# A change to a kernel

A Trainium2 kernel in Tile. Each change is traced through the code before it is run; then its result is given, and at the end why.

## The inputs

From the reference program:

~~~python
D_MODEL = 1024
BATCH = 1
SEQ = 1024
DEPTH = 1
DEC_BATCH = 8
DEC_SEQ = 8
PAST_LEN = 4096
PAGE_SIZE = 128
HEAD_DIM = 64
ATTN_W = D_MODEL // 2
CONV_W = D_MODEL // 4
POOL_W = D_MODEL - ATTN_W - CONV_W
MIX_W = ATTN_W + CONV_W + POOL_W
N_Q_HEADS = ATTN_W // HEAD_DIM
N_KV_HEADS = 2
Q_PER_KV = N_Q_HEADS // N_KV_HEADS
KV_W = N_KV_HEADS * HEAD_DIM
N_BRANCH = 3
CONV_HEADS = CONV_W // HEAD_DIM
CONV_K = 3
CONV_BUF = CONV_K - 1
POOL_WINDOWS = (2, 4, 8, 16)
POOL_GROUPS = len(POOL_WINDOWS)
POOL_GW = POOL_W // POOL_GROUPS
POOL_BUF = max(POOL_WINDOWS) - 1
CMP_BLOCK = 32
CMP_STRIDE = 16
SLC_BLOCK = 64
N_SLC = 16
WINDOW = 512
SLC_QBLOCK = 64
WIN_QBLOCK = 128
FFN_HIDDEN = -(-(8 * D_MODEL) // (3 * 256)) * 256
IN_WIDTHS = (ATTN_W,) + (KV_W,) * 6 + (N_Q_HEADS * N_BRANCH,) + (CONV_W,) * 3 + (POOL_W,)
IN_W = sum(IN_WIDTHS)
IN_SPLITS = tuple(np.cumsum(IN_WIDTHS)[:-1].tolist())
EPS = 1e-6
NEG = -1e30
FORCE = 1e4
ATTN_SCALE = HEAD_DIM ** -0.5
~~~

The reference program's inputs, by name, type and shape:

~~~text
x_prompt: float32 [1, 1024, 1024]
x_sample: float32 [8, 8, 1024]
cache_nsa_kv: float32 [1, 320, 128, 4, 2, 64]
state_win_kv: float32 [1, 8, 512, 2, 2, 64]
state_conv: float32 [1, 8, 2, 256]
state_pool: float32 [1, 8, 15, 256]
page_table: int32 [8, 32]
c_prompt: float32 [1, 1024]
c_sample: float32 [8, 1024]
norm_mix: float32 [1, 1024]
norm_ffn: float32 [1, 1024]
w_ada: float32 [1, 1024, 6144]
b_ada: float32 [1, 6144]
w_in: float32 [1, 1024, 2328]
w_out: float32 [1, 1024, 1024]
q_norm: float32 [1, 64]
k_norm: float32 [1, 3, 64]
cmp_pe: float32 [1, 2, 32, 64]
cmp_w1: float32 [1, 2, 2048, 64]
cmp_w2: float32 [1, 2, 64, 64]
conv_w: float32 [1, 3, 256]
conv_bias: float32 [1, 256]
pool_w: float32 [1, 4, 64, 64]
pool_scale: float32 [1, 256]
w_up: float32 [1, 1024, 5632]
w_down: float32 [1, 2816, 1024]
~~~

## The kernel

This version passes the check below. Parts that the changes do not touch are left out, as marked.

~~~python
from contextlib import ExitStack
import concourse.bass as bass
import concourse.tile as tile
from concourse import mybir
from concourse._compat import with_exitstack
F32 = mybir.dt.float32
F32R = mybir.dt.float32r
BF16 = mybir.dt.bfloat16
I32 = mybir.dt.int32
AF = mybir.ActivationFunctionType
OP = mybir.AluOpType
AX = mybir.AxisListType
PSUM = bass.MemoryType.PSUM
DRAM = bass.MemoryType.DRAM
P = 128
D = 1024
KT = D // P
SEQ = 1024
NB = 8
NT = 8
NS = NB * NT
T = SEQ + NS
CHUNKS = [(0, 384), (384, 384), (768, 320)]
HALF = 272
QUARTERS = [(HALF * c, HALF) for c in range(4)]
# ... lines 26 to 32 stand in the diff
AHEAD_W = 3
PAGES = 32
NPOOL = 320
NCMP = 255
NEG = -1e30
FORCE = 1e4
MARGIN = 1.2
AHEAD = 2000
EARLY = 3
PACE = 0.5
LATE_UNITS = 33
PINNED = ("q3",)
EPS = 1e-6
ORDER = ["q0", "q1", "q2", "q3", "ks", "kw", "kc", "vc", "cg0", "ch0", "bg0", "cg1", "ch1", "bg1", "p0", "p1"]
OUT_SHAPES = {
    "yT": (P, KT, T),
    "kcvcT": (P, 2, T),
# ... lines 50 to 57 left out
class Kernel:
    def __init__(self, ctx, tc, ins, outs):
        self.ctx, self.tc, self.nc, self.i, self.o = ctx, tc, tc.nc, ins, outs
        self.ps_ctx = None
        self.t = {"pe": 0.0, "act": 0.0, "dve": 0.0, "pool": 0.0, "dma": 0.0}
        self.table = None
        self.tasks = []
    def use(self, eng, cost, ready=0.0, table=None):
        if table is not None and table != self.table:
            self.table = table
            cost += 1.3
        self.t[eng] = max(self.t[eng], ready) + cost
        return self.t[eng]
    def spawn(self, prio, gen):
        self.tasks.append([prio if callable(prio) else lambda: prio, 0.0, gen])
    def run(self, *tasks):
        for prio, gen in tasks:
            self.spawn(prio, gen)
        while self.tasks:
            now = self.t["pe"]
            task = min((x for x in self.tasks if x[1] + MARGIN <= now), key=lambda x: x[0](), default=None)
            if task is None:
                task = min(self.tasks, key=lambda x: x[1])
                self.t["pe"] = max(now, task[1])
            try:
                task[1] = next(task[2]) or 0.0
            except StopIteration:
                self.tasks.remove(task)
    def hold(self, test):
        n = 0
        while not test():
# ... lines 89 to 93 left out
    def take(self, tag):
        f = self.free[tag]
        f.remove(min(f))
        return self.bank(tag)
    def give(self, tag, t):
        self.free[tag].append(t)
    def bank_of(self, tag):
        while not self.free[tag] or min(self.free[tag]) > self.t["pe"]:
# ... lines 102 to 117 left out
    def tr(self, out, in_, ident=None):
        self.t["pe"] += 0.11 if ident is None else 0.03
        return self.nc.tensor.transpose(out, in_, self.ident if ident is None else ident)
    def together(self, steps):
        last = steps[0]()
        for f in steps[1:]:
            with self.tc.issue_after(last.ins):
                last = f()
    def mm3(self, out, a, b, start, stop, chain=False):
        self.mm(out, a[0], b[0], start, False, chain)
        self.mm(out, a[0], b[1], False, False, chain)
        return self.mm(out, a[1], b[0], False, stop, chain)
    def evac(self, out, in_, n, ready=None):
        r = self.t["pe"] if ready is None else ready
        if max(self.t["act"], r) + 0.06 + n * 0.00083 <= max(self.t["dve"], r) + 0.07 + n * 0.00104:
            self.nc.scalar.activation(out, in_, AF.Copy)
# ... lines 134 to 136 left out
    def combine(self, out, a, b, op, n, ready=0.0, eng=None):
        cost = {"dve": 0.06 + n * 0.00107, "pool": 0.06 + n * 0.0023}
        if eng is None:
            eng = min(cost, key=lambda e: max(self.t[e], ready) + cost[e])
        (self.nc.vector if eng == "dve" else self.nc.gpsimd).tensor_tensor(out, a, b, op=op)
        return self.use(eng, cost[eng], ready) + 0.1
    def split(self, hi, lo, src, n, ready=0.0, eng="dve"):
        self.last_hi = self.nc.scalar.activation(hi, src, AF.Copy)
        r = self.use("act", 0.09 + n * 0.00084, ready)
        return self.combine(lo, src, hi.bitcast(F32), OP.subtract, n, r, eng)
    def bank(self, tag="b"):
        return self.ps.tile([P, 512], F32, name="bank", tag=tag, bufs=self.tags[tag])
    def psum_phase(self, name, tags):
        if self.ps_ctx is not None:
            self.ps_ctx.__exit__(None, None, None)
        self.ps_ctx = self.tc.tile_pool(name=name, bufs=1, space=PSUM, reuse_waits="tile")
        self.ps = self.ps_ctx.__enter__()
        self.tags = tags
        self.free = {k: [0.0] * n for k, n in tags.items()}
    def pool(self, name, side="right", **kw):
        return self.tc.tile_pool(name=name, bufs=1, side=side, reuse_waits="tile", **kw)
    def constants(self):
# ... lines 159 to 161 left out
        self.dram = self.ctx.enter_context(self.tc.tile_pool(name="dram", bufs=1, space=DRAM))
        def load(name, shape, dt=F32):
            t = c.tile(shape, dt, name="c_" + name)
            nc.gpsimd.dma_start(t, i[name])
            return t
        self.pt = c.tile([1, NB * PAGES], I32, name="pt")
        nc.sync.dma_start(self.pt, i["ptab"])
        self.load = load
# ... lines 170 to 185 left out
    def constants2(self):
        nc, c, load = self.nc, self.c, self.load
# ... lines 188 to 196 left out
        self.mod = c.tile([P, 6, KT, 9], F32, name="mod")
        self.s1 = c.tile([P, KT, 9], F32, name="s1")
        self.s2 = c.tile([P, KT, 9], F32, name="s2")
# ... lines 200 to 234 left out
    def constants3(self, c):
# ... lines 236 to 276 left out
        hi = tp.tile([P, 8], F32, name="hi")
# ... lines 278 to 281 left out
        nc.vector.tensor_scalar(hg, hi, 0.0, None, op0=OP.is_ge)
        self.hind = c.tile([P, 8], F32, name="hind")
        nc.vector.scalar_tensor_tensor(self.hind, hi, 7.0, hg, op0=OP.is_le, op1=OP.mult)
# ... lines 285 to 290 left out
    def ada_rounds(self, pool, rs, bufs, eng, tag):
        nc = self.nc
        steps = [(r, kq) for r in rs for kq in range(4)]
        W = {}
        def load(i):
            if i < len(steps):
                r, kq = steps[i]
                W[i] = []
                for g in range(4):
                    t = pool.tile([P, 2, 256], F32, name="wada", bufs=bufs)
                    self.ada_load = eng.dma_start(t, self.i["wada"][r * 4 + g, :, kq * 2:kq * 2 + 2, :])
                    W[i].append(t)
                W[i].append(self.use("dma", 2.9, self.t["pe"]) + 2.5)
            self.ada_loaded = i + 1
# ... lines 305 to 347 left out
        c0, n = CHUNKS[c]
# ... lines 349 to 375 left out
    def modulate(self, c, x, hi, lo, at):
        nc = self.nc
        c0, n = CHUNKS[c]
# ... lines 379 to 383 left out
        if np_ < n:
            r3 = lambda a: a.rearrange("p k (b t) -> p k b t", t=NT)
# ... lines 386 to 423 left out
        acc = yield from self.bank_of("b")
# ... lines 425 to 440 left out
    def gather(self, dst, name, b, p0, n, share=0):
        nc = self.nc
        E = mybir.EngineType
        for eng, et, a, m in ((nc.sync, E.SP, 0, n - share), (nc.gpsimd, E.Pool, n - share, share)):
            if m:
                _, regs = nc.values_load_multi_w_load_instructions(
# ... lines 447 to 456 left out
    def compress(self, pool, batches, ahead):
        nc = self.nc
        last = batches[-1] * 4 + 3 + ahead
# ... lines 460 to 492 left out
        src = uv.rearrange("p v (n g c) -> p v g n c", g=2, c=8)
# ... lines 494 to 504 left out
    def compress_prompt(self, pool):
        nc = self.nc
        yield from self.hold(lambda: self.cmp_done == EARLY)
        raw = self.stream_tile()
        dst = raw.rearrange("p n (v k g c) -> p v g n k c", v=2, k=KT, g=2)
        src = self.kcv[:, :, 0:SEQ].rearrange("p v (n c k q) -> p v q n k c", n=8, c=8, k=KT)
# ... lines 511 to 527 left out
    def compress_post(self, pool, b, vt, pre, r, w=256):
# ... lines 529 to 557 left out
        if b is None:
            self.tr(m[0:w, 256:256 + P], vc)
            nc.vector.tensor_copy(self.vcp, m[0:w, 256:256 + P])
            key, f = self.kcp, lambda a: a
        else:
# ... lines 563 to 566 left out
            key, f = kv[:, :, 0:P], lambda a: a.rearrange("p (h c) -> p h c", h=2)
# ... lines 568 to 579 left out
    def weights(self, pool, srcs, bufs=2, raw_bufs=2, lo_eng="dve"):
        nc = self.nc
        st = {"l": 0, "s": 0, "g": 0, "raw": {}, "hl": {}}
        def load():
            i = st["l"]
            if i < len(srcs):
                t = pool.tile([P, D], F32, name="w_raw", bufs=raw_bufs)
                nc.sync.dma_start(t, srcs[i])
                st["raw"][i] = (t, self.use("dma", 1.45, self.t["pe"]) + 2.0)
                st["l"] += 1
        def split():
            i = st["s"]
            if i < len(srcs):
                if i >= st["l"]:
                    load()
                t, at = st["raw"].pop(i)
                hi = pool.tile([P, D], F32R, name="w_hi", bufs=bufs)
                lo = pool.tile([P, D], F32R, name="w_lo", bufs=bufs)
                r = self.split(hi, lo, t, D, at, lo_eng)
                v = lambda a: a.rearrange("p (k m) -> p k m", m=P)
                st["hl"][i] = (v(hi), v(lo), r)
                st["s"] += 1
        def get():
            i = st["g"]
            if i >= st["s"]:
                split()
            st["g"] += 1
            return st["hl"].pop(i)
        return load, split, get
    def project(self, w, h, ch, n, acc=None, ks=range(KT)):
        acc = self.bank() if acc is None else acc
# ... lines 611 to 621 left out
        hi = pool.tile([P, KT, 280], F32R, name="wt_hi")
        lo = pool.tile([P, KT, 280], F32R, name="wt_lo")
        yield from self.hold(lambda: self.wt_raw)
        for half, (raw, at) in enumerate(self.wt_raw):
# ... lines 626 to 648 left out
    def head_norm(self, pool, out, acc, n, gain, tag="b", done=None):
# ... lines 650 to 703 left out
    def pooling_steps(self, pool, j):
# ... lines 705 to 711 left out
        E = L + NB * 23
# ... lines 713 to 758 left out
                y = pool.tile([P, 384], F32, name="py")
# ... lines 760 to 852 left out
        raw = pool.tile([P, 2, D], F32, name="p_raw")
        for x in range(2):
            nc.sync.dma_start(raw[:, x], self.i["wup"][j, x])
        at = self.use("dma", 2.9, self.t["pe"]) + 2.0
        src = self.up_operands(raw[:, 0], raw[:, 1])
# ... lines 858 to 874 left out
        steps = [(r, k) for r in (2, 4) for k in range(KT)]
        W = {}
        def load(i):
            if i < len(steps):
                r, k = steps[i]
                tiles = []
                for g in range(4):
                    t = pool.tile([P, 2, 256], F32, name="wada", bufs=4)
                    a = r * 4 + 2 * g
                    nc.sync.dma_start(t, self.i["wada"][a:a + 2, :, k, :].rearrange("n p f -> p n f"))
                    tiles.append(t)
                W[i] = tiles, self.use("dma", 2.9, self.t["pe"]) + 5.5
# ... lines 887 to 927 left out
        self.acc = None
# ... lines 929 to 967 left out
        Pt = pool.tile([P, 4, SEQ], F32, name="P", bufs=2)
# ... lines 969 to 1033 left out
        last = tiles[-1][0]
# ... lines 1035 to 1090 left out
    def sample_select(self, pool, p, st):
        nc = self.nc
        part = pool.tile([P, 12, P], F32, name="part", bufs=2)
        nm = pool.tile([P, 12], F32, name="nm", bufs=2)
        den = pool.tile([P, 12], F32, name="den", bufs=2)
        st.update(part=part, nm=nm, den=den)
# ... lines 1097 to 1116 left out
        for j, x in enumerate((8, 10)):
            nc.vector.tensor_tensor_reduce(out=sn[:, j], in0=S2[:, 64 * j:64 * j + 64], in1=self.m_new[:, p],
                                           scale=-1.0, scalar=3e38, op0=OP.add, op1=OP.min, accum_out=nm[:, x:x + 1])
# ... lines 1120 to 1264 left out
    def sample_combine(self, pool, st, p):
        nc = self.nc
        nm, den, part, gr = st["nm"], st["den"], st["part"], st["gr"]
# ... lines 1268 to 1344 left out
    def pair(self, x=None):
        if x is None:
            x, self.pairs = self.pairs % 4, self.pairs + 1
        return self.base.tile([P, 2, HALF], F32, name=f"pair{x}")
# ... lines 1349 to 1352 left out
    def piece(self, pool, src, ready, eng="dve", names=("w_hi", "w_lo"), bufs=9):
        hi = pool.tile([P, 512], F32R, name=names[0], bufs=bufs)
        lo = pool.tile([P, 512], F32R, name=names[1], bufs=bufs)
# ... lines 1356 to 1359 left out
        t = pool.tile([P, D], F32, name="w_raw", bufs=3)
        self.nc.sync.dma_start(t, src)
        return t, self.use("dma", 1.45, self.t["pe"]) + 2.0
    def output_projection(self, wp, pool, nt, x1, opened):
        nc = self.nc
        groups = ((0,), (1,), (2, 3))
        MIX = {(0, 3): 1, (0, 4): 1, (0, 5): 1, (0, 6): 1, (1, 2): 1, (1, 3): 1, (1, 4): 2, (1, 7): 4}
        FETCH = {(1, 0): 2, (1, 1): 2, (1, 3): 1, (1, 4): 1, (1, 5): 2}
        X = {**{(0, m): 1 for m in range(4, 8)}, (1, 5): 1, (1, 6): 1, (1, 7): 2, (2, 0): 2, (2, 1): 2}
        todo = [m for _ in groups for m in range(KT)]
        raw, ws, mx, parts = [], [], self.mix0, {}
        self.mix_hi = None
        def load():
            if todo:
                raw.append(self.weight_load(wp, self.i["wout"][todo.pop(0)]))
        def split():
            if raw:
                t, at = raw.pop(0)
                with self.tc.issue_after(self.mix_hi.ins) if self.mix_hi else ExitStack():
                    ws.append([self.piece(wp, self.halves(t[:, x * 512:x * 512 + 512]), at, None) for x in range(2)])
# ... lines 1380 to 1387 left out
        def mix(n=1):
            for _ in range(n):
                c, k0, t, at = mx.pop(0)
                with self.tc.issue_after(self.w_hi.ins) if c else ExitStack():
                    for k in range(2):
                        hi = pool.tile([P, HALF], F32R, name="mh", bufs=17)
                        lo = pool.tile([P, HALF], F32R, name="ml", bufs=17)
# ... lines 1395 to 1399 left out
        self.w_hi = self.last_hi
# ... lines 1401 to 1403 left out
        for _ in range(4):
# ... lines 1405 to 1413 left out
        for cs in groups:
            ss = {c: nt.tile([P, HALF], F32, name="n_ss", bufs=2) for c in cs}
            for m in range(KT):
                w = ws.pop(0)
                load()
                for c in cs:
# ... lines 1420 to 1422 left out
                    if c == m == 0:
                        for x, y in ((0, 0), (1, 0), (0, 1)):
                            for k in range(KT):
                                done = self.mm(acc[:, :HALF], wk[k][x], parts[c, k][y], x == y == k == 0, y == 1 and k == KT - 1)
                    else:
                        for k in range(KT):
                            done = self.mm3(acc[:, :HALF], wk[k], parts[c, k][:2], k == 0, k == KT - 1)
# ... lines 1430 to 1446 left out
        c0, n = QUARTERS[ch]
# ... lines 1448 to 1474 left out
    def operands(self, pool, nt, p, i, x1, H):
        if p:
            hi, lo = [pool.tile([P, 7, HALF], F32R, name=f"b_{x}{i}") for x in ("hi", "lo")]
            hi, lo = [[a[:, y] for y in range(7)] for a in (hi, lo)]
        else:
            if i == 0:
                self.first = [[pool.tile([P, 4, HALF], F32R, name=f"b_{x}{y}") for x in ("hi", "lo")] for y in range(7)]
            hi, lo = [[self.first[y][x][:, i] for y in range(7)] for x in range(2)]
        at = [self.h2_at[2 * p + c, i + 4 * h] for h in range(2) for c in range(2)]
# ... lines 1484 to 1486 left out
        src = {4: (B21, B11, OP.subtract), 5: (B22,), 2: (B11,), 1: (B11, B22, OP.add), 3: (B12, B22, OP.subtract),
               7: (B21, B22, OP.add), 6: (B11, B12, OP.add)}
# ... lines 1489 to 1498 left out
    def up_operands(self, ra, rb):
        A11, A12 = ra[:, 0:512], ra[:, 512:1024]
        A21, A22 = rb[:, 0:512], rb[:, 512:1024]
        return {4: (A22,), 5: (A11, A12, OP.add), 2: (A21, A22, OP.add), 1: (A11, A22, OP.add), 3: (A11,),
                7: (A12, A22, OP.subtract), 6: (A21, A11, OP.subtract)}
    def unit_weights(self, wp, n, raw, out):
        nc = self.nc
        while n not in raw:
# ... lines 1507 to 1509 left out
                parts = [wp.tile([P, 512], F32R, name=nm, bufs=9) for nm in ("w_hi", "w_lo")]
# ... lines 1511 to 1516 left out
        src = self.up_operands(ra, rb)
        for x in PRODUCTS:
            t, r = src[x][0], max(ta, tb)
            if len(src[x]) == 3:
                t = wp.tile([P, 512], F32, name="w_s", bufs=2)
                r = self.combine(t, *src[x], 512, r)
            out.append(self.piece(wp, t, r))
            yield
    def up(self, fp, j, p, W, H, step):
        nc = self.nc
        bank = {}
        g = self.pair(0 if (j, p) == (0, 1) else p + 2 * (j % 2 == 0))
        t1 = lambda name: fp.tile([P, HALF], F32, name=name, bufs=1)
        for y, x in enumerate(PRODUCTS):
            key = {4: "b", 5: "c", 2: "b", 1: "a", 3: "c", 7: "a", 6: "c"}[x]
            first = key not in bank
            yield max(W[y][2], self.op_at[p] if y == 0 else 0.0)
            if first:
                bank[key] = self.bank()
            acc = bank[key][:, :HALF]
            for i in range(4):
                w = [self.halves(a)[:, i] for a in W[y][:2]]
                self.mm3(acc, w, (H[p, i][0][y], H[p, i][1][y]), first and i == 0, i == 3, not first)
            self.products += 1
            b = bank["b"][:, :HALF]
            r = self.t["pe"]
            dve = lambda o, s, z, op: nc.vector.tensor_tensor(o, s, z, op=op)
            if x == 4:
                m4 = t1("f_m")
                nc.scalar.activation(m4, acc, AF.Copy)
                self.use("act", 0.32, r)
            elif x == 5:
                w5 = m4
                dve(w5, m4, acc, OP.subtract)
                self.use("dve", 0.35, r + 0.3)
            elif x == 1:
# ... lines 1553 to 1555 left out
            elif x == 3:
                s1 = g[:, 1]
                nc.scalar.activation(s1, acc, AF.Silu)
                self.use("act", 0.45, r, table="silu")
                dve(v, v, b, OP.subtract)
                self.use("dve", 0.35, r)
            elif x == 7:
# ... lines 1563 to 1567 left out
                dve(g[:, 0], s0, b, OP.mult)
                self.use("dve", 0.35, r)
            elif x == 6:
                dve(v, acc, v, OP.add)
                r = self.use("dve", 0.35, r)
                nc.gpsimd.tensor_tensor(g[:, 1], s1, v, op=OP.mult)
# ... lines 1574 to 1576 left out
    def down_operands(self, pool, j, p, g, r):
# ... lines 1578 to 1581 left out
        B1, B2 = self.hidden.pop((j & ~1, p)), self.hidden.pop((j | 1, p))
        T = {}
        def form(x, a, b):
            u, v = {5: ("A", 0), 6: ("A", 1), 7: ("C", 0), 4: ("C", 1)}[x]
            if v == 0:
                T[u] = pool.tile([P, 2, HALF], F32, name="f_T", bufs=2)
            T[x] = T[u][:, v]
            self.combine(T[x], a, T[b] if isinstance(b, int) else b, OP.subtract, HALF, r, "pool")
        def parts(src, x0):
            src = T[src] if isinstance(src, str) else src
            n = src.shape[1]
            if j == NH - 1 or j == NH - 2 or j < 2 and p == 0:
                dst = self.g_r[:, p, x0:x0 + n, RAW.index(j // 2)]
                if j == NH - 1 and p:
                    nc.gpsimd.dma_start(dst, src)
                else:
                    self.stores.append((self.steps + 1, dst, src))
                return
            t = self.gs.tile([P, 2, 2, HALF], F32R, name="f_s", bufs=3)
            self.split(t[:, 0:n, 0], t[:, 0:n, 1], src, n * HALF, self.t["pe"], None)
            self.stores.append((self.steps + 1, self.g_d[:, p, x0:x0 + n, j // 2], t[:, 0:n].bitcast(F32)))
        self.forming += [lambda f=f, v=v: f(*v) for f, v in (
            (form, (5, B1[:, 1], B1[:, 0])), (form, (7, B2[:, 1], B1[:, 1])), (parts, (B1[:, 0:1], 0)),
            (form, (6, B2[:, 1], 5)), (form, (4, B2[:, 0], 6)), (parts, (B2, 1)), (parts, ("A", 3)), (parts, ("C", 5)))]
        if j == NH - 1 and p:
            while self.forming:
                self.forming.pop(0)()
            self.store_hidden(self.steps + 2)
    def store_hidden(self, n):
        while self.stores and self.stores[0][0] <= n:
            self.nc.sync.dma_start(*self.stores.pop(0)[1:])
    def ffn(self, wp, fp, H, state, ahead):
# ... lines 1614 to 1616 left out
        for j, p in units:
            if not runs or runs[-1][0] != j:
                runs.append((j, []))
            runs[-1][1].append(p)
        raw = {}
        def load(n):
            if n < len(runs):
                j = runs[n][0]
                raw[n] = j if j < AHEAD_W else tuple(self.weight_load(wp, self.i["wup"][j, x]) for x in range(2))
        load(0)
        W = []
        prep = self.unit_weights(wp, 0, raw, W)
        for _ in range(7):
            next(prep)
        yield W[0][2]
        yield from self.hold(lambda: state["p0"])
        for n, (j, ps) in enumerate(runs):
            nxt = []
            load(n + 1)
            prep = self.unit_weights(wp, n + 1, raw, nxt) if n + 1 < len(runs) else self.down_first
            for z, p in enumerate(ps):
                if p:
                    yield from self.hold(lambda: state["p1"])
                last = z == len(ps) - 1
                def step(y, z=z, last=last, m=len(ps)):
                    self.steps += 1
                    self.store_hidden(self.steps)
                    if self.forming and (not last or j == NH - 1 or y % 3 == 0):
                        self.forming.pop(0)()
                    if not last:
                        if y in (2, 5):
                            next(prep, None)
                    else:
                        next(prep, None)
                        if prep is self.down_first:
                            next(prep, None)
                yield from self.up(fp, j, p, W, H, step)
                if n == len(runs) - 1 and z == 0:
                    state["close"]()
            for _ in prep if n + 1 < len(runs) else ():
                pass
# ... lines 1658 to 1784 stand in the diff
                v = t[:, n3:].rearrange("p (b t) -> p b t", t=NT)
                nc.vector.tensor_tensor(v, v, self.mod[:, 5, m, 1:9][:, :, None].to_broadcast([P, NB, NT]), op=OP.mult)
# ... lines 1787 to 1844 stand in the diff
        self.op_at = {0: 0.0, 1: 0.0}
        self.products = 0
        state = {"p0": False, "p1": False}
        H = {}
        wt_ = self.pool("wts", "left")
        wp = self.wts = wt_.__enter__()
        p0_ = self.pool("p0")
        p0 = p0_.__enter__()
        nt_ = self.pool("nt")
        nt = nt_.__enter__()
        xb_ = [self.pool(f"x1b{i}") for i in range(4)]
        xb = {}
        for i in reversed(range(4)):
            pool = xb_[i].__enter__()
            xb[i] = pool.tile([P, 2, 2, HALF], F32, name="x1b")
        xa_ = self.pool("x1a")
        xa = xa_.__enter__()
# ... lines 1862 to 1867 left out
        x1 = {"load": x_load, "at": lambda c, k: xa[c][:, k] if c < 2 else xb[k % 4][:, c - 2, k // 4]}
# ... lines 1869 to 1872 left out
            xa_.__exit__(None, None, None)
            state["p0"] = True
        self.spawn(0.5, first_pair())
        with self.pool("out", "left") as op:
            yield from self.output_projection(wp, op, nt, x1, None)
        f_ = self.pool("ffn", "left")
        fp = f_.__enter__()
        p1_ = []
        def second_pair():
            yield from self.hold(lambda: self.n2_done >= 4 and state["p0"])
            for i in range(4):
                p1_.append(self.pool(f"p1{i}", "left"))
                pool = p1_[-1].__enter__()
                yield from self.operands(pool, nt, 1, i, x1, H)
                xb_[i].__exit__(None, None, None)
            nt_.__exit__(None, None, None)
            p1_.append(self.pool("gs", "left"))
# ... lines 1890 to 1910 stand in the diff
        for _ in self.down_first:
            pass
        for q in reversed(p1_):
# ... lines 1914 to 1920 stand in the diff
        nc = self.nc
        self.rs = {}
        xs = {}
        def begin(pool, c, x):
            rs = pool.tile([P, 384], F32, name="n_rs", bufs=2)
            xs[c] = self.norm_load(c, x())
            self.spawn(0.4 + 0.1 * c, self.norm_scale(pool, c, rs, *xs[c]))
            self.spawn(0.4 + 0.1 * c, self.modulate(c, xs[c][0], h[c][0], h[c][1], self.h_at[c]))
        with self.pool("norm") as np_:
            with self.pool("ada") as ap:
                self.ada_setup(ap)
                begin(np_, 0, lambda: np_.tile([P, KT, CHUNKS[0][1]], F32, name="x0"))
                ada = self.ada_rounds(ap, (1, 0), 16, nc.sync, "b")
                t = next(ada)
                x1 = self.kv.rearrange("p v t -> p (v t)")[:, 0:KT * CHUNKS[1][1]]
                with self.tc.issue_after(self.ada_load.ins):
                    begin(np_, 1, lambda: x1.rearrange("p (k t) -> p k t", k=KT))
# ... lines 1938 to 1941 left out
            with self.pool("norm2") as n2:
                with self.tc.issue_after(self.ada_load.ins):
                    begin(n2, 2, lambda: n2.tile([P, KT, CHUNKS[2][1]], F32, name="x2"))
# ... lines 1945 to 1947 left out
    def build(self):
        nc = self.nc
        self.ada_at = {}
        self.h_at = [[0.0] * KT for _ in CHUNKS]
# ... lines 1952 to 1958 left out
        self.raw = {}
# ... lines 1960 to 1973 left out
        self.stream = st_.__enter__()
        cp_ = self.pool("cmp", "left")
        self.cp = cp = cp_.__enter__()
        kp_ = self.pool("kv")
        kp = kp_.__enter__()
# ... lines 1979 to 1982 left out
        hp = hp_.__enter__()
        h = [(hp.tile([P, KT, n], F32R, name=f"h_hi{c}"), hp.tile([P, KT, n], F32R, name=f"h_lo{c}"))
             for c, (_, n) in enumerate(CHUNKS)]
# ... lines 1986 to 1998 left out
        with self.pool("att", "left") as ap:
            self.K = [[ap.tile([P, 64 + SEQ], F32R, name=f"k{x}{j}") for x in "hl"] for j in range(2)]
            with ExitStack() as opened:
                self.run((0, self.attention(ap, kp_, opened)), (3, self.sample(opened, cp, range(EARLY, NB))))
# ... lines 2003 to 2007 left out
        self.x1_d = self.dram.tile([P, KT, T], F32, name="x1_d")
        self.g_d = self.dram.tile([P, 2, 7, NH // 2, 2, HALF], F32, name="g_d")
        self.g_r = self.dram.tile([P, 2, 7, 2, HALF], F32, name="g_r")
# ... lines 2011 to 2014 left out
        self.steps = 0
# ... lines 2016 to 2018 left out
def decoder_step(ctx: ExitStack, tc: tile.TileContext, ins, outs):
    Kernel(ctx, tc, ins, outs).build()
def layout(inp):
# ... lines 2022 to 2027 left out
    x = np.concatenate([f["x_prompt"][0], f["x_sample"].reshape(NS, D)], 0)
    d["xT"] = feat(x.T)
    cc = np.concatenate([f["c_prompt"], f["c_sample"], np.zeros((23, D), np.float32)], 0)
# ... lines 2031 to 2040 left out
    kc, vc, ks, vs, kw, vw = [w[:, 512 + P * k:512 + P * k + P] for k in range(6)]
    gates = w[:, 1280:1304]
    bg, cg, ch, pi = [w[:, 1304 + 256 * k:1560 + 256 * k] for k in range(4)]
    tiles += [ks, kw, kc, vc]
    for j in range(2):
        s = slice(P * j, P * j + P)
        tiles += [cg[:, s], ch[:, s], bg[:, s]]
    tiles += [pi[:, :P], pi[:, P:]]
    d["win"] = c(np.stack([feat(t).reshape(P, D) for t in tiles]))
# ... lines 2050 to 2053 left out
    d["wout"] = c(wo.reshape(KT, P, KT, P).transpose(2, 1, 0, 3)).reshape(KT, P, D)
    d["wup"] = c(f["w_up"][0].reshape(KT, P, 2, NH, P).transpose(3, 2, 1, 0, 4)).reshape(NH, 2, P, D)
    d["wdown"] = c(f["w_down"][0].reshape(NH, P, D))
# ... lines 2057 to 2062 left out
        u.append(np.concatenate([w1[kv, o].transpose(1, 2, 0, 3).reshape(P, 8, 64) for o in order], -1))
        pl.append(np.stack([pe[kv, o].transpose(1, 2, 0).reshape(P, 8) for o in (0, 1)], -1))
# ... lines 2065 to 2072 left out
    raw = pool[:, :, 0:2].reshape(NPOOL, 8, 8, 2, 2, 2, 64)
    raw = raw.transpose(0, 3, 6, 4, 2, 5, 1).reshape(NPOOL, P, 256)
# ... lines 2075 to 2113 left out
def kernel(**inputs):
# ... lines 2115 to 2121 left out
    ins = {k: nc.dram_tensor("in_" + k, a.shape, _mybir.dt.from_np(a.dtype), kind="ExternalInput").ap()
# ... lines 2123 to 2129 left out
~~~

## The check

Each version is built for the chip and then run in the instruction-level simulator with its race detector on. The run must end, and the outputs must be finite and agree with the reference within bounds. A version can fail by a data race, a semaphore race, a deadlock, NaN or inf, wrong values, a read of memory that it has not written, or a refusal by the build. The simulator fills memory that was never written with NaN and refuses most reads of bytes that still belong to an earlier tile. Tile gives a tile its slot at its first write; tiles of one tag take their slots in the order in which the code first writes them, while other ready work may be reordered; a deadlock over slots is found when the kernel is built.

## Change 1, to the kernel above

~~~diff
--- before.py
+++ after.py
@@ -26,7 +26,7 @@
 PRODUCTS = (4, 5, 2, 1, 3, 7, 6)
 DOWN = ((1, 2), (3, 4), (5, 6), (7, 8), (0, 9), (10,))
 RAW = (0, 10)
-DOWN_PRODUCTS = (1, 2, 6, 5, 7, 3, 4)
+DOWN_PRODUCTS = (2, 1, 6, 7, 4, 5, 3)
 STORED = {1: 0, 2: 1, 3: 2, 5: 3, 6: 4, 7: 5, 4: 6}
 HID = 2816
 NH = HID // P
@@ -1658,127 +1658,125 @@
             W = nxt
             if n == NH // 2:
                 self.tc.keep_in_program_order(self.nc.sync.dma_start(self.o["winKV"], self.i["swinKV"]))
-    def down_weights(self, group, h, pool, names, bufs, out):
-        nc = self.nc
-        src = self.i["wdown"].rearrange("(k z) p d -> z p k d", z=2)
-        ks, q = group
-        R, at = [], 0.0
-        for z in range(2):
-            t = self.wts.tile([P, D], F32, name="w_raw", bufs=3)
-            v = t[:, :q * 512].rearrange("p (k m) -> p k m", k=q)
-            nc.sync.dma_start(v, src[z][:, ks, h * 512:h * 512 + 512])
-            at = self.use("dma", 0.73 * q, self.t["pe"]) + 2.0
-            R.append(v)
-        yield
-        A11, A21, A12, A22 = [R[z][:, :, 256 * y:256 * y + 256] for z in range(2) for y in range(2)]
-        n = q * 256
-        view = lambda t: t[:, :n].rearrange("p (k m) -> p k m", k=q)
-        def combine(t, a, b, op, r):
-            if t is None:
-                t = view(self.wts.tile([P, 512], F32, name="w_s", bufs=2))
-            return t, self.combine(t, a, b, op, n, r, "pool")
-        s1, r1 = combine(None, A21, A22, OP.add, at)
-        s2, r2 = combine(None, s1, A11, OP.subtract, r1)
-        for x in (1, 2, 6, 5, 4, 7, 3):
-            t, r = {1: (A11, at), 2: (A12, at), 4: (A22, at), 6: (s2, r2)}.get(x, None) or ((s1, r1) if x == 5 else (s3, r3) if x == 7 else (s2, r2))
-            hi = pool().tile([P, 512], F32R, name=names[0], bufs=bufs)
-            lo = pool().tile([P, 512], F32R, name=names[1], bufs=bufs)
-            r = self.split(view(hi), view(lo), t, n, r)
-            out[x] = (hi, lo)
-            if x == 6:
-                _, r2 = combine(s2, A12, s2, OP.subtract, r)
-            elif x == 5:
-                s3, r3 = combine(None, A11, A21, OP.subtract, r)
-            yield
-    def down_tokens(self, pool, steps, out):
-        row = lambda e, p: 0 if (e, p) == (len(DOWN) - 2, 0) else 1 if e == len(DOWN) - 1 else None
-        raw, todo = [], [v for v in steps if row(*v[2:4]) is not None]
-        def load(n):
-            for ks, q, e, p, x in todo[:n]:
-                t = self.dp.tile([P, HALF], F32, name="g_raw", bufs=6)
-                self.nc.sync.dma_start(t, self.g_r[:, p, STORED[x], row(e, p)])
-                raw.append((t, self.use("dma", 0.37, self.t["pe"]) + 2.0))
-            del todo[:n]
-        for ks, q, e, p, x in steps:
-            if (e, p, x) == (len(DOWN) - 3, 1, DOWN_PRODUCTS[-2]):
-                load(6)
-            t = pool.tile([P, 2, 2, HALF], F32R, name="g", bufs=14)
-            if row(e, p) is None:
-                self.nc.sync.dma_start(t.bitcast(F32)[:, :q], self.g_d[:, p, STORED[x], ks])
-            else:
-                src, at = raw.pop(0)
-                if q == 2:
-                    self.nc.sync.dma_start(t.bitcast(F32)[:, 1], self.g_d[:, p, STORED[x], DOWN[e][1]])
-                self.split(t[:, 0, 0], t[:, 0, 1], src, HALF, at, None)
-                load(1)
-            out[e, p, x] = (t[:, :, 0], t[:, :, 1])
-            yield
     def down_gate(self, out, acc, m, c):
         nc = self.nc
         n = min(HALF, SEQ - c * HALF)
-        self.last_gate = nc.vector.scalar_tensor_tensor(out[:, :n], acc[:, :n], self.mod[:, 5, m, 0:1], out[:, :n],
-                                                        op0=OP.mult, op1=OP.add)
+        nc.vector.scalar_tensor_tensor(out[:, :n], acc[:, :n], self.mod[:, 5, m, 0:1], out[:, :n], op0=OP.mult, op1=OP.add)
         if n < HALF:
             nc.vector.tensor_tensor(out[:, n:], out[:, n:], acc[:, n:HALF], op=OP.add)
-        return self.use("dve", 0.35 + (0.1 if n < HALF else 0), self.t["pe"] + 0.1)
-    def down_share(self, acc, m, c):
-        nc = self.nc
+        self.use("dve", 0.35 + (0.1 if n < HALF else 0), self.t["pe"] + 0.1)
+    def down_plan(self):
+        jobs = []
+        groups = [(slice(g[0], g[-1] + 1, max(1, g[-1] - g[0])), len(g)) for g in DOWN]
+        src = self.i["wdown"].rearrange("(k z) p d -> z p k d", z=2)
+        raw, temp = {}, {}
+        self.d_w, self.d_g, self.d_n = {}, {}, 0
+        def load(tag, y, z, e):
+            ks, q = groups[e]
+            if tag == "X":
+                v = self.d_x[:, 2 * e:2 * e + q]
+            else:
+                v = self.wts.tile([P, D], F32, name="w_raw", bufs=3)[:, :q * 512].rearrange("p (k m) -> p k m", k=q)
+            self.nc.sync.dma_start(v, src[z][:, ks, y * 512:y * 512 + 512])
+            raw[tag, e] = v, self.use("dma", 0.73 * q, self.t["pe"]) + 2.0
+        def form(x, e):
+            q = groups[e][1]
+            X = self.d_x[:, 2 * e:2 * e + q] if x != 2 else None
+            if x in (2, 1, 4):
+                v, r = raw[{2: "a", 1: "X", 4: "d"}[x], e]
+            elif x == 7:
+                v, r = X, 0.0
+            else:
+                t, r = raw[{6: "c", 5: "e", 3: "f"}[x], e]
+            for z in range(q):
+                if x in (2, 1, 4, 7):
+                    w = v[:, z]
+                    at = r
+                else:
+                    w = self.wts.tile([P, 512], F32, name="w_s", bufs=2)
+                    at = self.combine(w, t[:, z], X[:, z], OP.subtract if x == 3 else OP.add, 512, r, "pool")
+                k = self.d_n % 16
+                self.d_n += 1
+                pool, names, bufs = (self.wts, ("w_hi", "w_lo"), 9) if k < 9 else (self.dp, ("d_hi", "d_lo"), 7)
+                hi, lo = [pool.tile([P, 512], F32R, name=nm, bufs=bufs) for nm in names]
+                if x == 7:
+                    self.nc.scalar.activation(hi, w, AF.Copy, scale=-1.0)
+                    at = self.use("act", 0.52, at)
+                    self.nc.vector.scalar_tensor_tensor(lo, w, -1.0, hi.bitcast(F32), op0=OP.mult, op1=OP.subtract)
+                    self.use("dve", 0.6, at)
+                else:
+                    self.split(hi, lo, w, 512, at)
+                self.d_w[x, 2 * e + z] = hi, lo
+            if x == 4:
+                self.combine(X, X, v, OP.add, 512 * q, r, "pool")
+        def update(e):
+            X = self.d_x[:, 2 * e:2 * e + groups[e][1]]
+            t, r = raw["b", e]
+            self.combine(X, t, X, OP.subtract, 512 * groups[e][1], r, "pool")
+        def tokens(f, x, p, g):
+            t = self.dg.tile([P, 3, 2, HALF], F32R, name="g", bufs=7)
+            self.nc.sync.dma_start(t.bitcast(F32), self.g_d[:, p, STORED[x], 1 + 3 * g:4 + 3 * g])
+            for j in range(3):
+                pos = 3 * g + j
+                self.d_g[f, pos if pos < 8 else 9] = t[:, j, 0], t[:, j, 1]
+        def raw_load(f, x, p):
+            t = self.pair()
+            g = self.dg.tile([P, 2, 2, HALF], F32R, name="g_hl", bufs=2)
+            self.nc.sync.dma_start(t[:, p:], self.g_r[:, p, STORED[x], p:])
+            if p:
+                self.nc.sync.dma_start(g.bitcast(F32)[:, 0], self.g_d[:, p, STORED[x], 0])
+            temp[f] = t, g, self.use("dma", 0.75, self.t["pe"]) + 2.0
+        def raw_split(f, p):
+            t, g, at = temp.pop(f)
+            self.split(g[:, p:, 0], g[:, p:, 1], t[:, p:], (2 - p) * HALF, at)
+            self.d_g[f, 8], self.d_g[f, 10] = [(g[:, z, 0], g[:, z, 1]) for z in range(2)]
+        def add(at, f, *v):
+            jobs.append((at, lambda: f(*v)))
+        for e in range(6):
+            first = (-8, -5, -3, -1, 0, 1)[e]
+            add(first - 4, load, "a", 0, 1, e)
+            add(first, form, 2, e)
+            add(4 + 2 * e, load, "X", 0, 0, e)
+            add(8 + 2 * e, form, 1, e)
+            add(16 + 2 * e, load, "b", 1, 0, e)
+            add(20 + 2 * e, update, e)
+            add(26 + 2 * e, load, "c", 1, 1, e)
+            add(30 + 2 * e, form, 6, e)
+            add(52 + 2 * e, form, 7, e)
+            add(70 + 2 * e, load, "d", 1, 1, e)
+            add(74 + 2 * e, form, 4, e)
+            add(92 + 2 * e, load, "e", 0, 0, e)
+            add(96 + 2 * e, form, 5, e)
+            add(114 + 2 * e, load, "f", 0, 1, e)
+            add(118 + 2 * e, form, 3, e)
+        self.d_phases = [(x, p) for x in DOWN_PRODUCTS for p in ((0, 1) if x != 3 else (1, 0))]
+        for f, (x, p) in enumerate(self.d_phases):
+            for g in range(3):
+                add(max(11 * f + 3 * g - 18, (-7, -6.5, -5)[g] if f == 0 else g - 2), tokens, f, x, p, g)
+            add(max(11 * f - 4, 0.1), raw_load, f, x, p)
+            add(max(11 * f, 2), raw_split, f, p)
+        for at, c, h in ((1, 0, 0), (6, 2, 0), (38, 1, 0), (40, 3, 0), (58, 1, 1), (60, 3, 1), (82, 0, 1), (84, 2, 1)):
+            add(at, lambda c, h: self.x1_back(c, h), c, h)
+        jobs.sort(key=lambda v: v[0])
+        self.d_jobs = jobs
+    def x1_back(self, c, h):
         n = min(HALF, SEQ - c * HALF)
-        t = self.dp.tile([P, HALF], F32, name="d_m", bufs=6)
-        self.last_share = nc.scalar.activation(t[:, :n], acc[:, :n], AF.Copy, scale=self.mod[:, 5, m, 0:1])
-        if n < HALF:
-            nc.scalar.activation(t[:, n:], acc[:, n:HALF], AF.Copy)
-        return t, self.use("act", 0.32 + (0.1 if n < HALF else 0), self.t["pe"] + 0.1)
-    def down_plan(self):
-        groups = [(slice(g[0], g[-1] + 1, max(1, g[-1] - g[0])), len(g)) for g in DOWN]
-        W, G, plan = {}, {}, []
-        tok = [(ks, q, e, p, x) for e, (ks, q) in enumerate(groups) for p in range(2) for x in DOWN_PRODUCTS]
-        self.d_tok = None
-        self.d_tok_n = 0
-        for e in range(len(groups)):
-            for h in range(2):
-                at = 14 * (4 * e - 2 + 2 * h)
-                W[e, h] = {}
-                plan.append((at + 6 if (e, h) == (0, 1) else at - 8, ("w", e, h)))
-                first, every = (14, 1.9) if (e, h) == (0, 1) else (1, 3.7)
-                plan += [(at + first + every * y, ("w", e, h)) for y in range(7)]
-            for p in range(2):
-                first, every = (1, 3) if p == 0 else (22, 3.2) if e else (28.5, 1.2)
-                plan += [(14 * (4 * e - 2) + first + every * y, ("g",)) for y in range(7)]
-        plan.sort(key=lambda v: v[0])
-        return groups, W, G, plan, tok
-    def down_step(self, d, v):
-        groups, W, G, plan, tok = d
-        if v[0] == "g":
-            self.d_tok_n += 1
-            with self.tc.issue_after(self.x_first.ins) if 7 < self.d_tok_n <= 14 else ExitStack():
-                next(self.d_tok)
-            return
-        e, h = v[1:]
-        if (e, h) not in self.d_w:
-            even = h == 0
-            self.d_w[e, h] = self.down_weights(groups[e], h, lambda: self.wts if even else self.dp,
-                                               ("w_hi", "w_lo") if even else ("d_hi", "d_lo"), 9 if even else 7, W[e, h])
-        next(self.d_w[e, h])
-    def down_run(self, d, dp):
-        nc = self.nc
-        groups, W, G, plan, tok = d
+        self.nc.sync.dma_start(self.x2[c][:, 4 * h:4 * h + 4, :n], self.x1_d[:, 4 * h:4 * h + 4, c * HALF:c * HALF + n])
+    def down_pump(self, s):
+        while self.d_jobs and self.d_jobs[0][0] <= s:
+            self.d_jobs.pop(0)[1]()
+    def down_run(self, dp):
+        nc = self.nc
         self.dp = dp
-        x2 = {}
+        x2 = self.x2 = {}
+        self.d_x = dp.tile([P, 11, 512], F32, name="d_x")
+        for c in range(4):
+            x2[c] = dp.tile([P, KT, HALF], F32, name=f"x2{c}")
         xs = dp.tile([P, KT, NS], F32, name="x2s")
-        for c in (3, 2, 0, 1):
-            x2[c] = dp.tile([P, KT, HALF], F32, name=f"x2{c}")
         n3 = SEQ - 3 * HALF
-        x1q = [(h, c) for h in range(2) for c in range(4)]
-        def x1_load():
-            for h, c in x1q[:2]:
-                n = min(HALF, SEQ - c * HALF)
-                self.x_first = nc.sync.dma_start(x2[c][:, 4 * h:4 * h + 4, :n],
-                                                 self.x1_d[:, 4 * h:4 * h + 4, c * HALF:c * HALF + n])
-            del x1q[:2]
-        x1_load()
-        slot = 0
-        last = len(groups) - 1
+        bank = {}
+        s = 0
+        self.down_pump(s)
         def done(m, c):
             t = x2[c][:, m]
             if c == 3:
@@ -1787,58 +1785,40 @@
                 nc.vector.tensor_tensor(t[:, n3:], t[:, n3:], xs[:, m], op=OP.add)
                 self.use("dve", 0.27)
             nc.sync.dma_start(self.o["yT"][:, m, c * HALF:c * HALF + HALF], t)
-        for e, (_, q) in enumerate(groups):
-            for h in range(2):
-                for p in range(2):
-                    bank, part = {}, {}
-                    if e == 1 and h == p == 0:
-                        with self.tc.issue_after(self.last_share.ins):
-                            nc.scalar.dma_start(xs, self.x1_d[:, :, SEQ:])
-                    for x in DOWN_PRODUCTS:
-                        for i in range(2):
-                            key = {2: "x", 5: "z", 3: "z"}.get(x, "y"), i
-                            new = x in (1, 2, 5)
-                            if new:
-                                bank[key] = self.bank()
-                            acc = bank[key][:, :HALF]
-                            w, g = W[e, h][x], G[e, p, x]
-                            for z in range(q):
-                                s = slice(256 * z + P * i, 256 * z + P * i + P)
-                                self.mm3(acc, (w[0][:, s], w[1][:, s]), (g[0][:, z], g[1][:, z]), new and z == 0,
-                                         z == q - 1, not new)
-                            ma, mb, c0, c1 = 4 * h + i, 4 * h + 2 + i, 2 * p, 2 * p + 1
-                            add = lambda m, c, v: self.combine(x2[c][:, m], x2[c][:, m], v[0], OP.add, HALF, v[1], "pool")
-                            if x == 1:
-                                if e == last:
-                                    self.down_gate(x2[c0][:, ma], acc, ma, c0)
-                                else:
-                                    part[i] = self.down_share(acc, ma, c0)
-                            elif x == 2:
-                                self.down_gate(x2[c0][:, ma], acc, ma, c0)
-                                if e < last:
-                                    add(ma, c0, part[i])
-                            elif x == 6:
-                                add(ma, c1, self.down_share(acc, ma, c1))
-                            elif x == 5:
-                                self.down_gate(x2[c1][:, mb], acc, mb, c1)
-                            elif x == 7:
-                                add(mb, c1, self.down_share(acc, mb, c1))
-                            elif x == 3:
-                                self.down_gate(x2[c1][:, ma], acc, ma, c1)
-                            elif x == 4:
-                                self.down_gate(x2[c0][:, mb], acc, mb, c0)
-                            if e == last and x in (2, 7, 3, 4):
-                                done(*{2: (ma, c0), 7: (mb, c1), 3: (ma, c1), 4: (mb, c0)}[x])
-                            if slot == 15:
-                                with self.tc.issue_after(self.last_gate.ins):
-                                    nc.vector.memset(x2[3][:, :, n3:], 0.0)
-                            if x == 7 and i == 0:
-                                x1_load()
-                            slot += 1
-                            while plan and plan[0][0] <= slot:
-                                with self.tc.issue_after(self.last_share.ins) if slot < 42 else ExitStack():
-                                    self.down_step(d, plan.pop(0)[1])
-                            yield 0.0
+        def out(x, p, i):
+            m, c = {2: (i, 0), 1: (i, 0), 6: (i, 1), 7: (4 + i, 1), 4: (4 + i, 0), 5: (4 + i, 1), 3: (i, 1)}[x]
+            c += 2 * p
+            self.down_gate(x2[c][:, m], bank["xyyyyzz"[(2, 1, 6, 7, 4, 5, 3).index(x)], p][i][:, :HALF], m, c)
+            if x in (1, 4, 5, 3):
+                done(m, c)
+        for f, (x, p) in enumerate(self.d_phases):
+            key = "xyyyyzz"[(2, 1, 6, 7, 4, 5, 3).index(x)], p
+            new = x in (2, 1, 5)
+            if new:
+                bank[key] = [self.bank() for _ in range(4)]
+            last = f == len(self.d_phases) - 1
+            def product(i, k):
+                w, g = self.d_w[x, k], self.d_g[f, k]
+                c = slice(P * i, P * i + P)
+                self.mm3(bank[key][i][:, :HALF], (w[0][:, c], w[1][:, c]), g, new and k == 0, k == 10, not new)
+            if last:
+                for i in range(4):
+                    for k in range(11):
+                        product(i, k)
+                    out(x, p, i)
+                    yield 0.0
+                break
+            for k in range(11):
+                for i in range(4):
+                    product(i, k)
+                s += 1
+                self.down_pump(s)
+                if f == 1 and k == 5:
+                    nc.gpsimd.memset(x2[3][:, :, n3:], 0.0)
+                    nc.scalar.dma_start(xs, self.x1_d[:, :, SEQ:])
+                yield 0.0
+            for i in range(4):
+                out(x, p, i)
     def tail(self):
         nc = self.nc
         self.h2_at = {}
@@ -1890,21 +1870,16 @@
             self.gs = p1_[-1].__enter__()
             state["p1"] = True
         self.spawn(0.5, second_pair())
-        d = self.down_plan()
-        self.d_w = {}
+        self.down_plan()
         opened = []
         def close():
             p0_.__exit__(None, None, None)
             opened.append(self.pool("down_g"))
-            self.d_tok = self.down_tokens(opened[0].__enter__(), d[4], d[2])
+            self.dg = opened[0].__enter__()
         state["close"] = close
         def down_first():
-            plan = d[3]
-            while plan and plan[0][0] <= 0:
-                n = next((n for n, v in enumerate(plan) if v[1][0] == "w" or self.d_tok), None)
-                if plan[n][0] > 0:
-                    break
-                self.down_step(d, plan.pop(n)[1])
+            for at in (-9.0, -8.0, *(0.5 * x - 7.0 for x in range(14))):
+                self.down_pump(at)
                 yield
         self.down_first = down_first()
         yield from self.ffn(wp, fp, H, state, 3)
@@ -1914,7 +1889,7 @@
             q.__exit__(None, None, None)
         f_.__exit__(None, None, None)
         with self.pool("down", "left") as dp:
-            yield from self.down_run(d, dp)
+            yield from self.down_run(dp)
         opened[0].__exit__(None, None, None)
         wt_.__exit__(None, None, None)
     def front(self, h):
~~~

### Trace

1. Hunks in order.
- `DOWN_PRODUCTS` becomes (2,1,6,7,4,5,3).
- `down_weights` and `down_tokens` go. `down_plan` now builds timed jobs over `w_raw` (3), `w_s` (2), `w_hi/w_lo` (9), `d_hi/d_lo` (7), `g` (7), `g_hl` (2), the base pairs and `d_x`.
- `down_gate` loses its returns; `down_share` and its `d_m` go.
- `x1_back` and `down_pump` are new.
- `down_run` loops over 14 phases of 11 steps, with four banks per key.
- `tail` pumps jobs from `down_first` and keeps the `down_g` pool as `self.dg`.

2. Algebra of the weights. `load` takes y as the output half and z as the k parity, so a=A12, X=A11, b=A21, c=d=A22, e=A11, f=A12. Form 2 gives A12 and form 1 gives A11. `update` makes X=A21-A11. Form 6 is A22+X=A21+A22-A11=S2. Form 7 is -X=A11-A21: hi comes with `scale=-1.0`, lo as w·(-1)-hi. Form 4 is A22, after which X+A22=S2. Form 5 is A11+S2=A21+A22. Form 3 is A12-S2. All seven equal the removed code's operands.

3. Outputs. Bank y holds P1, then +P6, +P7, +P4; z holds P5, then +P3; x holds P2. `out` sends 2 and 1 to C11, 6 (P1+P6) to C12, 7 to C22, 4 to C21, 5 to C22, 3 (P5+P3) to C12. `done` fires on 1, 4, 5 and 3, each the last addition to its quadrant. Phase order (3,1),(3,0) changes nothing in the sums.

4. Do k positions of weights and tokens agree? `DOWN` puts pairs 1..8 at positions 0..7, pair 0 at 8, 9 at 9, 10 at 10. `tokens` reads `1 + 3 * g:4 + 3 * g`; pos 0..7 are pairs 1..8 and pos 8 (pair 9) is stored under 9. `raw_split` fills 8 and 10. For p=0 both come from `g_r`; for p=1 pair 0 comes from `g_d[..., 0]` and pair 10 from `g_r[..., 1:]`. That matches the condition in `parts`, `j < 2 and p == 0` or the last two j.

5. Names before `down_run`. Is `self.dp` or `d_x` used too soon? Jobs pumped by `down_first` end at -0.5. Forms at -8,-5,-3,-1 take d_n 0..7, all below 9, hence `self.wts`. Form (2,4) is at 0, after `self.dp = dp` and `d_x`. `self.dg` is first needed at -7. If the last run has both p, z=0 advances `prep` at y=2 and 5 (-9,-8), then `close()` runs, and z=1 advances fourteen times. 2+14=16 equals the generator's length. The unit list is left out.

6. Weight slots, 16 in rotation. Tile n reuses n-16. First trips: form (1,2) at 12 writes n=15,16; 16 reuses (2,0), last read at f=1,k=0, before s=12. Form (1,5) at 18 reuses position 5, read by s=17. Middle: form (6,2) at 34 writes 26,27, reusing (2,10), read by 22, and (1,0), read by 34. Forms 7, 4, 5 and 3 come 22 steps apart, as the products do; form (3,2) at 122 needs (5,0), read at f=11,k=0, before pump 122. Last: form (3,5) at 128 precedes f=12 at 132. In the final FFN run seven of the nine `w_hi` are live: form (2,0) takes the spare two, form (2,1) at -5 comes in the y=2 step, when products 0 and 1 are over.

7. Token slots. Index 3f+g reuses index minus 7. For g=0 the old tile is read until 11f-23 and the load is at 11f-18; for g=1, 11f-19 against 11f-15; for g=2, 11f-16 against 11f-12. `g_hl`: f=2 is first written at 22 over f=0, read by 11; f=12 at 128 over f=10, read by 121; f=13 at the pump for s=143, which is reached at the end of f=12. No cycle there.

8. `w_raw`, three slots. a3 follows form (2,0); a5 and form (2,2) are both at -3, with the form added first. Around 28: load c1 (added for e=1) sorts before `update(4)` (e=4), while b4, c0 and b5 are live. Is this a slot deadlock? c1's DMA waits for b4's release by `update(4)`, a gpsimd operation that needs only b4, already loaded, and X after form (1,4) at 16. It needs no new slot and nothing behind c1 on the sync queue, and ready work may pass. c1 is delayed, with no cycle. c2 at 30 has form (6,0) ahead of it.

9. DRAM order. `tokens` for f=0 reads p=0 pairs 1..9 from -7 on, far wider than the old (1,2). Are the pair-9 stores already issued? With runs in j order, the forming for (19,0) gets 4 pops in its own run, then 7 and 3 in run 20, so its 8 items finish there, and the stores flush a step later. The (19,1) items finish by run 21's z=0, before f=1 tokens at -2. `g_r` reads start at 0.1, after the final `store_hidden(self.steps + 2)`. The call site is left out.

10. Banks. (2,0) and (2,1) take eight; (1,0) and (1,1) take those after evacuation and hold all eight to f=8 and f=9. (5,0) at f=10 reuses (4,0)'s. This needs eight "b" buffers; the tag table is left out. PSUM has eight banks, and the Trainium skill says one `first_mm` clears only its own bank, so groups in separate banks do not disturb each other.

11. x1 and the sample columns. Loads at 1, 6, 38, 40, 58, 60, 82, 84 precede the first gates at 11, 22, 55, 66, 77, 88, 99, 110. `x2[3][:, :, 208:]` is cleared at s=17, and `x1_back` writes only `:n`, so nothing overwrites it. `xs` is loaded before its first `done`. Gates have one PSUM input each; gpsimd touches SBUF only.

12. Space. `dp` was 34816+2048+28672+6528+6528=78592 and is now 22528+34816+2048+28672=88064. `down_g` was 14·4352=60928 and is 7·6528+2·4352=54400. With `wts` 53248 the sum is 195712. The FFN phase that passes already holds 53248+60928·2+13056+4352+at least 2176, near 194700. The difference is about 1 KiB; the base total cannot be formed.

13. No fault is established. The riskiest accesses are the early wide `g_d` reads, closed by the FIFO of `self.forming` and `store_hidden(self.steps)`, and the eight live banks, whose count is not printed. Residual risks are space and the bank count. The forecast is a pass.

Verdict before the run: it passes the check (chance of passing: 77 in 100).

### Result

The version passed the check.

## Why change 1 passed

A near version produced NaN or inf:

~~~text
NonfiniteError: g_r_10597 has 34816 nan elements, 50%
~~~

From that version to this one:

~~~diff
--- before.py
+++ after.py
@@ -1722,11 +1722,13 @@
         def raw_load(f, x, p):
             t = self.pair()
-            self.nc.sync.dma_start(t, self.g_r[:, p, STORED[x]])
-            temp[f] = t, self.use("dma", 0.75, self.t["pe"]) + 2.0
-        def raw_split(f):
-            src, at = temp.pop(f)
-            t = self.dg.tile([P, 2, 2, HALF], F32R, name="g_hl", bufs=2)
-            self.split(t[:, :, 0], t[:, :, 1], src, 2 * HALF, at)
-            self.d_g[f, 8], self.d_g[f, 10] = [(t[:, z, 0], t[:, z, 1]) for z in range(2)]
+            g = self.dg.tile([P, 2, 2, HALF], F32R, name="g_hl", bufs=2)
+            self.nc.sync.dma_start(t[:, p:], self.g_r[:, p, STORED[x], p:])
+            if p:
+                self.nc.sync.dma_start(g.bitcast(F32)[:, 0], self.g_d[:, p, STORED[x], 0])
+            temp[f] = t, g, self.use("dma", 0.75, self.t["pe"]) + 2.0
+        def raw_split(f, p):
+            t, g, at = temp.pop(f)
+            self.split(g[:, p:, 0], g[:, p:, 1], t[:, p:], (2 - p) * HALF, at)
+            self.d_g[f, 8], self.d_g[f, 10] = [(g[:, z, 0], g[:, z, 1]) for z in range(2)]
         def add(at, f, *v):
             jobs.append((at, lambda: f(*v)))
@@ -1753,5 +1755,5 @@
                 add(max(11 * f + 3 * g - 18, (-7, -6.5, -5)[g] if f == 0 else g - 2), tokens, f, x, p, g)
             add(max(11 * f - 4, 0.1), raw_load, f, x, p)
-            add(max(11 * f, 2), raw_split, f)
+            add(max(11 * f, 2), raw_split, f, p)
         for at, c, h in ((1, 0, 0), (6, 2, 0), (38, 1, 0), (40, 3, 0), (58, 1, 1), (60, 3, 1), (82, 0, 1), (84, 2, 1)):
             add(at, lambda c, h: self.x1_back(c, h), c, h)
~~~

The easiest place to break is the fetch of hidden pair 0 for p=1. `parts` sends a product to `g_r` only if `j == NH - 1 or j == NH - 2 or j < 2 and p == 0`. So pair 10 goes to row 1 for both p, but pair 0 goes to row 0 only for p=0. For p=1, pair 0 is split and stored in `g_d[..., 0]`, and `g_r[:, 1, ..., 0]` is never written.

The near version loaded both rows for both p with `self.nc.sync.dma_start(t, self.g_r[:, p, STORED[x]])`. That slice has 128·2·272 = 69632 elements. Its unwritten row has 128·272 = 34816, which is the message's 34816 NaN, 50%. The message names `g_r`; that p=1 is the half at fault follows from the code.

This version reads `self.g_r[:, p, STORED[x], p:]`, fetches the already split pair 0 from `self.g_d[:, p, STORED[x], 0]` into `g.bitcast(F32)[:, 0]`, and splits only `t[:, p:]` into `g[:, p:]`, so the fetched parts are not overwritten. The kernel before had the same protection: `row(e, p)` gave row 0 only for `(len(DOWN) - 2, 0)` and row 1 for the last group, and the remaining cases read `g_d`. The deciding rule comes from the code's store condition; that unwritten memory holds NaN is the check's stated behaviour.

The trace in hindsight. The forecast was right, and step 4 decided it: it matched both sources of pairs 0 and 10 to the condition in `parts`. Step 13 ranked the early `g_d` reads and the banks above this fetch, though the near run failed at the fetch. Steps 5 and 9 rest on a left-out unit list and call sites, step 10 on the left-out tag table, and step 12 on a base total that cannot be formed. The build and run settle that the space and banks suffice, that no slot deadlock was found, and that the simulator reported no unwritten read or race there. They settle nothing about timing on a chip.

To carry over. When a reload of spilled tiles is regrouped, take each index (here p and pair) through the store's condition, and check that the load reads the buffer and form that this condition wrote.
